# A change to a kernel

A Trainium2 kernel in Tile. Each change is traced through the code before it is run; then its result is given, and at the end why.

## The inputs

From the reference program:

~~~python
D_MODEL = 1024
BATCH = 1
SEQ = 256
DEPTH = 1
MEM_TOKENS = 256
GRID_W = 64
Q_BLOCK = 128
ROPE_THETA = 10000.0
A_HEADS = 8
A_KV_HEADS = 2
A_GROUP = A_HEADS // A_KV_HEADS
A_HEAD_DIM = D_MODEL // 16
D_A = A_HEADS * A_HEAD_DIM
B_HEADS = 4
B_HEAD_DIM = D_MODEL // 16
B_VDIM = 2 * B_HEAD_DIM
D_B = B_HEADS * B_VDIM
D_MIX = D_A + D_B
A_Q_COLS = A_HEADS * A_HEAD_DIM
A_KV_COLS = A_KV_HEADS * A_HEAD_DIM
B_QK_COLS = B_HEADS * 2 * B_HEAD_DIM
B_V_COLS = B_HEADS * B_VDIM
D_IN_PROJ = A_Q_COLS + 2 * A_KV_COLS + 2 * B_QK_COLS + B_V_COLS
IN_SPLITS = (A_Q_COLS,
             A_Q_COLS + A_KV_COLS,
             A_Q_COLS + 2 * A_KV_COLS,
             A_Q_COLS + 2 * A_KV_COLS + B_QK_COLS,
             A_Q_COLS + 2 * A_KV_COLS + 2 * B_QK_COLS)
MEM_HEADS = 4
MEM_HEAD_DIM = D_MODEL // MEM_HEADS
N_EXPERTS = 32
TOP_K = 4
D_FF = D_MODEL
SWIGLU_LIMIT = 7.0
SWIGLU_ALPHA = 1.702
DEEPNORM_ALPHA = (2.0 * DEPTH) ** 0.25
LN_EPS = 1e-5
RMS_EPS = 1e-6
def setup_inputs(seed: int = 0) -> dict:
    key = jax.random.key(seed)
    ks = jax.random.split(key, 32)
    L, D, E, F = DEPTH, D_MODEL, N_EXPERTS, D_FF
    def nrm(k, shape, std):
        return std * jax.random.normal(k, shape, jnp.float32)
    def gain(k, shape):
        return 1.0 + nrm(k, shape, 0.02)
    return {
        'x': nrm(ks[0], (BATCH, SEQ, D), 1.0),
        'mem': nrm(ks[1], (BATCH, MEM_TOKENS, D), 1.0),
        'w_in': nrm(ks[2], (L, D, D_IN_PROJ), D ** -0.5),
        'a_q_norm': gain(ks[3], (L, A_HEAD_DIM)),
        'a_k_norm': gain(ks[4], (L, A_HEAD_DIM)),
        'b_lambda_q1': nrm(ks[5], (L, B_HEAD_DIM), 0.1),
        'b_lambda_k1': nrm(ks[6], (L, B_HEAD_DIM), 0.1),
        'b_lambda_q2': nrm(ks[7], (L, B_HEAD_DIM), 0.1),
        'b_lambda_k2': nrm(ks[8], (L, B_HEAD_DIM), 0.1),
        'b_subln': gain(ks[9], (L, B_VDIM)),
        'w_mix_out': nrm(ks[10], (L, D_MIX, D), D_MIX ** -0.5 * DEEPNORM_BETA),
        'ln1_g': gain(ks[11], (L, D)),
        'ln1_b': nrm(ks[12], (L, D), 0.02),
        'w_mem_q': nrm(ks[13], (L, D, D), D ** -0.5),
        'w_mem_kv': nrm(ks[14], (L, D, 2 * D), D ** -0.5),
        'w_mem_out': nrm(ks[15], (L, D, D), D ** -0.5 * DEEPNORM_BETA),
        'ln2_g': gain(ks[16], (L, D)),
        'ln2_b': nrm(ks[17], (L, D), 0.02),
        'w_router': nrm(ks[18], (L, D, E), D ** -0.5),
        'b_router': nrm(ks[19], (L, E), 0.01),
        'w_e_gate': nrm(ks[20], (L, E, D, F), D ** -0.5),
        'b_e_gate': nrm(ks[21], (L, E, F), 0.02),
        'w_e_up': nrm(ks[22], (L, E, D, F), D ** -0.5),
        'b_e_up': nrm(ks[23], (L, E, F), 0.02),
        'w_e_down': nrm(ks[24], (L, E, F, D), F ** -0.5 * DEEPNORM_BETA),
        'b_e_down': nrm(ks[25], (L, E, D), 0.02),
        'ln3_g': gain(ks[26], (L, D)),
        'ln3_b': nrm(ks[27], (L, D), 0.02),
    }
def setup_inputs(seed=0):
    import zlib
    import numpy as np
    out = dict(_drawn_inputs(seed))
    spreads = {}
    factors = {'a_q_norm': 8.0,
     'a_k_norm': 8.0,
     'b_lambda_q1': 8.0,
     'b_subln': 5.462,
     'b_router': 3.294,
     'b_e_gate': 8.0,
     'b_e_up': 8.0,
     'b_e_down': 6.496,
     'ln3_g': 2.801,
     'ln3_b': 3.118}
    for name, (base, spread) in spreads.items():
        noise = np.random.default_rng([zlib.crc32(name.encode()), seed]).standard_normal(out[name].shape)
        drawn = base * np.exp(spread * noise) if base else spread * noise
        out[name] = jnp.asarray(drawn.astype(out[name].dtype))
    for name, factor in factors.items():
        out[name] = (out[name] * factor).astype(out[name].dtype)
    return out
~~~

## The kernel

This version passes the check below. Parts that the changes do not touch are left out, as marked.

~~~python
import math
from contextlib import ExitStack
import numpy as np
import concourse.bass as bass
import concourse.tile as tile
from concourse import mybir
from concourse.bass import ds
from concourse._compat import with_exitstack
F32 = mybir.dt.float32
F32R = mybir.dt.float32r
BF = mybir.dt.bfloat16
I32 = mybir.dt.int32
U32 = mybir.dt.uint32
AF = mybir.ActivationFunctionType
OP = mybir.AluOpType
# ... lines 16 to 18 left out
D = 1024
# ... lines 20 to 25 left out
LIMIT = 7.0
SWI = 1.702
GRID_W = 64
THETA = 10000.0
NSTATIC = 2
SCAP = 64
CAPS = [192, 128, 96, 96, 96, 96] + [64] * 10 + [32] * 14
# ... lines 33 to 43 stand in the diff
    t = np.arange(NTOK)
    def cs(pos, dim):
        inv = np.float32(THETA) ** (-np.arange(0, dim, 2, dtype=np.float32) / np.float32(dim))
        ang = pos.astype(np.float32)[:, None] * inv.astype(np.float32)[None, :]
        return np.cos(ang).astype(np.float32), np.sin(ang).astype(np.float32)
    cr, sr = cs(t // GRID_W, 32)
    cc, sc = cs(t % GRID_W, 32)
    cb, sb = cs(t, 64)
    tab = np.concatenate([cr, cr, cc, cc, -sr, sr, -sc, sc, cb, cb, -sb, sb], axis=1)
    return np.ascontiguousarray(tab.astype(np.float32))
def jobs_of(cap):
    out, base = [], 0
    while cap - base >= 64:
        out.append((base, 64))
        base += 64
    if cap > base:
        out.append((base, cap - base))
    return out
@with_exitstack
def layer(ctx, tc, a, out):
    nc = tc.nc
# ... lines 65 to 120 stand in the diff
    w_kv = a["w_mem_kv"][0]
    L_mk = [half_loads(w_kv, 0), half_loads(w_kv, 512)]
    L_mv = [half_loads(w_kv, 1024)]
    L_mix = [half_loads(a["w_mix_out"][0], 0), half_loads(a["w_mix_out"][0], 512)]
    L_mv.append(half_loads(w_kv, 1536))
    L_q = [half_loads(a["w_mem_q"][0], 0), half_loads(a["w_mem_q"][0], 512)]
    L_o = [half_loads(a["w_mem_out"][0], 0), half_loads(a["w_mem_out"][0], 512)]
# ... lines 128 to 131 left out
    def expert_loads(get_e):
        res = []
        for j, v in enumerate((wg_v, wu_v, wd_v)):
            for i in range(4):
                def src(v=v, i=i):
# ... lines 137 to 140 left out
                res.append(add_load(src, 2))
        return res
    L_e = []
    for e in range(NSTATIC):
        L_e.append(expert_loads(lambda e=e: e))
    for r in ORDER:
        box = {}
        def get_e(r=r, box=box):
            if "v" not in box:
                box["v"] = nc.values_load(ids_i[0:1, r:r + 1], engines=[SP], min_val=0, max_val=NE - 1)
            return box["v"]
        L_e.append(expert_loads(get_e))
    ident = cst.tile([128, 128], F32)
# ... lines 154 to 172 stand in the diff
    gk = core.tile([128, 64], F32)
    nc.scalar.dma_start(gq, a["a_q_norm"].to_broadcast([128, 64]))
    nc.scalar.dma_start(gk, a["a_k_norm"].to_broadcast([128, 64]))
    lams = core.tile([128, 4, 64], F32)
    for i, n in enumerate(("b_lambda_q1", "b_lambda_k1", "b_lambda_q2", "b_lambda_k2")):
        nc.scalar.dma_start(lams[:, i, :], a[n].to_broadcast([128, 64]))
    rows = core.tile([40, 128], F32)
    for i, n in enumerate(("ln1_g", "ln1_b", "ln2_g", "ln2_b")):
        nc.scalar.dma_start(rows[8 * i:8 * i + 8, :], a[n].rearrange("o (k p) -> (o k) p", p=128))
    nc.scalar.dma_start(rows[32:33, :], a["b_subln"])
    wr = cst.tile([128, 8, NE], F32)
# ... lines 184 to 196 stand in the diff
    eps_rms = cst.tile([128, 1], F32)
    V.memset(eps_rms, RMS_EPS)
    iota = cst.tile([128, 256], F32)
    G.iota(iota, pattern=[[1, 256]], base=-64, channel_multiplier=0, allow_small_or_imprecise_dtypes=True)
    tri = cst.tile([128, 2, 256], BF)
    G.memset(tri, 1.0)
    for c in range(2):
        G.affine_select(tri[:, c, :], tri[:, c, :], pattern=[[1, 256]], compare_op=OP.is_gt, fill=0.0,
                        base=-128 * c, channel_multiplier=-1)
    for c in range(2):
        G.affine_select(tri[:, c, :], tri[:, c, :], pattern=[[1, 256]], compare_op=OP.not_equal, fill=512.0,
                        base=-128 * c, channel_multiplier=-1)
# ... lines 209 to 211 left out
    for j in range(3):
        G.iota(ecol[32 * j:32 * j + 32, :], pattern=[[0, 1]], base=0, channel_multiplier=1,
# ... lines 214 to 217 left out
    V.scalar_tensor_tensor(keyc0, capc, 64.0, ecol, op0=OP.mult, op1=OP.add)
    sub512 = cst.tile([96, 1], F32)
    V.tensor_scalar(sub512, capc, 512.0, None, op0=OP.add)
    erow = cst.tile([96, NE], F32)
    G.iota(erow, pattern=[[1, NE]], base=0, channel_multiplier=0, allow_small_or_imprecise_dtypes=True)
# ... lines 223 to 230 left out
    while r0 < NE:
        cap = CAPS[r0] if r0 < len(CAPS) else 0
        r1 = r0
        while r1 < NE and (CAPS[r1] if r1 < len(CAPS) else 0) == cap:
# ... lines 235 to 241 left out
    V.tensor_reduce(nlam[:, 0:2], lprod, axis=AX.X, op=OP.add)
    S.activation(nlam[:, 0:2], nlam[:, 0:2], AF.Exp)
# ... lines 244 to 254 left out
    def transposes(dst, src, evac, bk_):
        for k0 in range(0, 8, 2):
            p = bk_()
            pv = p.rearrange("p (k t) -> p k t", k=2)
            for k in range(2):
                for c in range(2):
                    T.transpose(pv[:, k, 128 * c:128 * c + 128], src[:, c, 128 * (k0 + k):128 * (k0 + k) + 128], ident)
            evac(dst, pv, k0)
    def put(dst, sl, pv):
        S.copy(dst[0][:, sl, :], pv)
# ... lines 265 to 285 stand in the diff
        return act.tile([128, 512], F32, name="t512", tag="t512", bufs=T512)
    def rope(ps, ct, st, nh, hd, dst, perm8=False):
        v = ps.rearrange("p (h d) -> p h d", d=64)
        cosb = ct[:, None, :].to_broadcast([128, nh, 64])
        tc_ = t512()
        V.tensor_tensor(tc_[:, 0:nh * 64].rearrange("p (h d) -> p h d", d=64), v, cosb, op=OP.mult)
        ts_ = t512()
        half = hd // 2
        nr = 64 // hd
        if nr == 1:
            x = ps.rearrange("p (h t i) -> p h t i", t=2, i=half)
# ... lines 297 to 300 left out
        else:
            x = ps.rearrange("p (h r t i) -> p h r t i", r=nr, t=2, i=half)
            d = ts_[:, 0:nh * 64].rearrange("p (h r t i) -> p h r t i", r=nr, t=2, i=half)
            sv = st.rearrange("p (r t i) -> p r t i", r=nr, t=2)
            for t in range(2):
                V.tensor_tensor(d[:, :, :, t, :], x[:, :, :, 1 - t, :],
                                sv[:, None, :, t, :].to_broadcast([128, nh, nr, half]), op=OP.mult)
        if perm8:
            f = lambda t: t.rearrange("p (g j d) -> p g j d", g=2, d=64)
# ... lines 310 to 322 stand in the diff
    G.memset(kTB[64:128, :, 0, :], 0.0)
    G.memset(kTB[0:64, :, 1, :], 0.0)
    ssq = act.tile([128, 2, 10], F32)
# ... lines 326 to 344 stand in the diff
        S.activation(sq, pq[c], AF.Square)
        V.tensor_reduce(ssq[:, c, 0:8], sq.rearrange("p (h d) -> p h d", d=64), axis=AX.X, op=OP.add)
        sk = tmp(128, "sk")
        S.activation(sk, pkv[c][:, 0:128], AF.Square)
        V.tensor_reduce(ssq[:, c, 8:10], sk.rearrange("p (h d) -> p h d", d=64), axis=AX.X, op=OP.add)
    qA, kA = [], []
    for c in range(2):
        q = t512()
        rope(pq[c], tabq[:, c, 0:64], tabq[:, c, 64:128], 8, 32, q, True)
        k = tmp(128, "kro")
        rope(pkv[c][:, 0:128], tabk[:, c, 0:64], tabk[:, c, 64:128], 2, 32, k)
        S.copy(vA[:, c, :], pkv[c][:, 128:256])
        qA.append(q)
        kA.append(k)
    S.activation(rst, ssq, AF.Sqrt, bias=eps_rms, scale=1.0 / 64)
# ... lines 360 to 362 left out
    for c in range(2):
        kn = tmp(128, "kn")
        V.tensor_tensor(kn.rearrange("p (h d) -> p h d", d=64), kA[c].rearrange("p (h d) -> p h d", d=64),
                        rst[:, c, 8:10].unsqueeze(2).to_broadcast([128, 2, 64]), op=OP.mult)
        kA[c] = kn
    p = bank()
    for c in range(2):
        T.transpose(p[:, 128 * c:128 * c + 128], kA[c], ident)
    S.copy(kTA[0:64, 0, :], p[0:64, 0:256])
    S.copy(kTA[64:128, 1, :], p[64:128, 0:256])
    for j0 in range(0, 4, 2):
        p = bank()
        pv = p.rearrange("p (j t) -> p j t", j=2)
        for j in range(2):
            for c in range(2):
                T.transpose(pv[:, j, 128 * c:128 * c + 128],
                            qA[c][:, 128 * (j0 + j):128 * (j0 + j) + 128], ident)
        V.tensor_copy(qTA[:, j0:j0 + 2, :], pv)
    def softmax_parts(p, nsc, scale_aps, scale_imm):
        mx = tmp(2, "mx", 4)
        V.tensor_reduce(mx, p.rearrange("p (h s) -> p h s", h=2), axis=AX.X, op=OP.max)
# ... lines 384 to 386 left out
        for i in range(2):
            if scale_aps is not None:
# ... lines 389 to 392 left out
            S.activation(e[:, 256 * i:256 * i + 256], p[:, 256 * i:256 * i + 256], AF.Exp, bias=nb[:, i:i + 1],
                         scale=scale_aps[i] if scale_aps is not None else scale_imm, accum_out=sm[:, i:i + 1])
# ... lines 395 to 397 left out
    def transpose_p(parts):
        p = bank()
        pv = p.rearrange("p (k t) -> p k t", k=2)
        for c in range(2):
            for k in range(2):
                T.transpose(pv[:, k, 128 * c:128 * c + 128], parts[c][:, 128 * k:128 * k + 128], ident)
        pt = act.tile([128, 2, NTOK], F32, name="pt", tag="pt", bufs=PTS)
# ... lines 405 to 411 stand in the diff
        for c in range(2):
            p = bank()
            T.matmul(p, qTA[:, j, 128 * c:128 * c + 128], kTA.rearrange("p h t -> p (h t)"), start=True, stop=True)
            e, rs = softmax_parts(p, nsq[:, c, j:j + 5:4], [scq[:, c, j:j + 1], scq[:, c, j + 4:j + 5]], None)
            for i in range(2):
                V.tensor_scalar(e[:, 256 * i:256 * i + 256], e[:, 256 * i:256 * i + 256], rs[:, i:i + 1], None, op0=OP.mult)
            pr.append(e)
        for i in range(2):
            PT[j + 4 * i] = transpose_p([pr[0][:, 256 * i:256 * i + 256], pr[1][:, 256 * i:256 * i + 256]])
        if j % 2:
            for i in (j // 2, j // 2 + 2):
                p = bank()
# ... lines 424 to 427 left out
                                 PT[2 * i + u][:, k, :], start=(k == 0), stop=(k == 1))
                put(OT, slice(i, i + 1), p[:, 0:256].unsqueeze(1))
    p = bank()
    T.transpose(p[:, 0:33], rows[0:33, :], ident[0:33, 0:33])
    cols = act.tile([128, 33], F32)
    V.tensor_copy(cols, p[:, 0:33])
    g08 = act.tile([128, 1], F32)
# ... lines 435 to 444 stand in the diff
        done(2)
    for j0 in range(0, 4, 2):
        p = bank()
        pv = p.rearrange("p (j t) -> p j t", j=2)
        for j in range(2):
            for c in range(2):
                T.transpose(pv[:, j, 128 * c:128 * c + 128], bq[c][:, 128 * (j0 + j):128 * (j0 + j) + 128], ident)
        V.tensor_copy(qTB[:, j0:j0 + 2, :], pv)
    for j0 in range(0, 4, 2):
        p = bank()
        pv = p.rearrange("p (j t) -> p j t", j=2)
        for j in range(2):
            for c in range(2):
# ... lines 458 to 471 stand in the diff
        for c in range(2):
            p = bank()
            T.matmul(p, qTB[:, hh, 128 * c:128 * c + 128], kTB[:, hh].rearrange("p h t -> p (h t)"), start=True, stop=True)
            e, rs = softmax_parts(p, None, None, 0.125)
            lr = tmp(1, "lr", 4)
            V.tensor_scalar(lr, rs[:, 1:2], lam, None, op0=OP.mult)
            V.tensor_scalar(e[:, 256:512], e[:, 256:512], lr, None, op0=OP.mult)
            V.scalar_tensor_tensor(e[:, 0:256], e[:, 0:256], rs[:, 0:1], e[:, 256:512], op0=OP.mult, op1=OP.subtract)
            pr.append(e)
        PTB.append(transpose_p([pr[0][:, 0:256], pr[1][:, 0:256]]))
    sB = act.tile([128, 2, 4], F32)
    ob = []
    for c in range(2):
        p = bank()
# ... lines 486 to 490 left out
        S.activation(sq, p, AF.Square)
        V.tensor_reduce(sB[:, c, :], sq.rearrange("p (h d) -> p h d", d=128), axis=AX.X, op=OP.add)
        ob.append(p)
    S.activation(sB, sB, AF.Sqrt, bias=eps_rms, scale=1.0 / 128)
    V.reciprocal(sB, sB)
    onat = []
    for c in range(2):
# ... lines 498 to 500 left out
        onat.append(o)
    for j0 in range(0, 4, 2):
        p = bank()
        pv = p.rearrange("p (j t) -> p j t", j=2)
        for j in range(2):
            for c in range(2):
                T.transpose(pv[:, j, 128 * c:128 * c + 128], onat[c][:, 128 * (j0 + j):128 * (j0 + j) + 128], ident)
# ... lines 508 to 532 stand in the diff
            for h in range(2):
                V.scalar_tensor_tensor(r[:, 512 * h:512 * h + 512], base[c][:, 512 * h:512 * h + 512], ALPHA,
                                       ps_of(c, h), op0=OP.mult, op1=OP.add)
                V.bn_stats(st[:, h, :], r[:, 512 * h:512 * h + 512])
            mv = act.tile([128, 2], F32, name="mv", tag="mv", bufs=2)
            V.bn_aggr(mv, st)
            sd = act.tile([128, 1], F32, name="sd", tag="sd", bufs=2)
            S.activation(sd, mv[:, 1:2], AF.Sqrt, bias=eps_ln)
            V.reciprocal(sd, sd)
            V.tensor_scalar(r, r, mv[:, 0:1], sd, op0=OP.subtract, op1=OP.mult)
            zs.append(r)
        return zs
# ... lines 545 to 554 stand in the diff
    def zT(dst, zs, gi):
        for k0 in range(0, 8, 2):
            p = bank()
            pv = p.rearrange("p (k t) -> p k t", k=2)
            for k in range(2):
                for c in range(2):
                    T.transpose(pv[:, k, 128 * c:128 * c + 128], zs[c][:, 128 * (k0 + k):128 * (k0 + k) + 128], ident)
            for k in range(2):
                kk = k0 + k
                gc_, bc_ = cols[:, gi + kk:gi + kk + 1], cols[:, gi + 8 + kk:gi + 9 + kk]
                if isinstance(dst, list):
                    t = act.tile([128, 256], F32, name="zt", tag="zt", bufs=2)
                    V.tensor_scalar(t, pv[:, k, :], gc_, bc_, op0=OP.mult, op1=OP.add)
                    S.copy(dst[0][:, kk, :], t)
                    V.tensor_tensor(dst[1][:, kk, :], t, dst[0].bitcast(F32)[:, kk, :], op=OP.subtract)
                elif k:
# ... lines 571 to 602 stand in the diff
    for x_, n in enumerate(("b_e_gate", "b_e_up")):
        b = b3[x_]
        o = keep.tile([96, D], BF, name=n + "3")
        G.tensor_copy(o, b)
        G.tensor_tensor(b, b, o, op=OP.subtract)
        G.tensor_copy(o[32:64, :], b[32:64, :])
        G.tensor_copy(o[64:96, :], b[64:96, :])
        G.tensor_tensor(b[64:96, :], b[64:96, :], o[64:96, :], op=OP.subtract)
# ... lines 611 to 617 stand in the diff
            p = bank()
            for i in range(2):
                for k in range(2):
                    jb = 2 * (2 * hp + i) + k
                    T.matmul(p[:, 256 * i:256 * i + 256], QTM[:, jb, 128 * c:128 * c + 128], KTM[:, jb, :],
                             start=(k == 0), stop=(k == 1))
# ... lines 624 to 626 left out
            pr.append(e)
        for i in range(2):
            h = 2 * hp + i
            pt = transpose_p([pr[0][:, 256 * i:256 * i + 256], pr[1][:, 256 * i:256 * i + 256]])
            p = bank()
            for b in range(2):
                for k in range(2):
                    T.matmul(p[:, 256 * b:256 * b + 256], VM[:, k, 256 * h + 128 * b:256 * h + 128 * b + 128],
# ... lines 635 to 645 stand in the diff
        e_.tensor_tensor(t, z2[c], lnb[:, 0, :], op=OP.mult)
        e_.tensor_tensor(x2[:, c, :].rearrange("t (k p) -> t p k", k=8), t.rearrange("t (p k) -> t p k", k=8),
                         lnb[:, 1, :].rearrange("t (p k) -> t p k", k=8), op=OP.add)
    lt = bank()
    for k in range(8):
        T.matmul(lt[0:NE, 0:NTOK], wr[:, k, :], X2T[:, k, :], start=(k == 0), stop=(k == 7))
    lts = t512()[0:NE, 0:NTOK]
    S.activation(lts, lt[0:NE, 0:NTOK], AF.Identity, bias=br)
    lg = bank()
    for c in range(2):
        T.transpose(lg[:, NE * c:NE * c + NE], lts[:, 128 * c:128 * c + 128], ident[0:NE, 0:NE])
# ... lines 657 to 667 left out
    G.iota(er128, pattern=[[1, NE]], base=0, channel_multiplier=0, allow_small_or_imprecise_dtypes=True)
# ... lines 669 to 672 left out
    V.tensor_reduce(mask, hit, axis=AX.X, op=OP.add)
# ... lines 674 to 677 left out
    V.tensor_tensor(ex, lgs, mx8[:, :, 0:1].to_broadcast([128, 2, NE]), op=OP.subtract)
    S.activation(ex, ex, AF.Exp)
    V.tensor_tensor(ex, ex, mask, op=OP.mult)
    es = late.tile([128, 2], F32)
    V.tensor_reduce(es, ex, axis=AX.X, op=OP.add)
    V.reciprocal(es, es)
    comb = late.tile([128, 2, NE], F32)
    V.tensor_tensor(comb, ex, es.unsqueeze(2).to_broadcast([128, 2, NE]), op=OP.mult)
    pp = bank()
# ... lines 687 to 689 left out
    V.tensor_scalar(posT, pp[0:NE, 0:NTOK], sub512[0:NE, :], None, op0=OP.subtract)
    pc = bank()
# ... lines 692 to 695 left out
    keyc = keep.tile([96, 1], F32)
    V.tensor_scalar(keyc, pc[0:96, 0:1], keyc0, None, op0=OP.subtract)
    keyr = late.tile([96, NE], F32)
    V.tensor_tensor(keyr, pc[0:96, 8:8 + NE], keyr0, op=OP.subtract)
    gtm = late.tile([96, NE], F32)
    rank = late.tile([96, 1], F32)
    V.tensor_scalar(gtm, keyr, keyc, 0.0, op0=OP.is_gt, op1=OP.add, accum_out=rank)
# ... lines 703 to 705 left out
    pi = bank()
    T.matmul(pi[0:1, 0:NE], ecol[0:NE, :], perm[0:NE, 0:NE], start=True, stop=True)
    V.tensor_copy(ids_i, pi[0:1, 0:NE])
    ct_ = bank()
    for c in range(2):
        T.transpose(ct_[0:NE, 128 * c:128 * c + 128], comb[:, c, :], ident)
    combT = keep.tile([128, NTOK], F32)
    G.memset(combT, 0.0)
    S.copy(combT[0:NE, :], ct_[0:NE, 0:NTOK])
    pos = cst.tile([128, 2, NC_], F32)
    cmb = cst.tile([128, 2, NC_], F32)
    for dst, src, eng in ((pos, posT, V.tensor_copy), (cmb, combT, S.copy)):
        p = bank()
        for c in range(2):
# ... lines 720 to 730 stand in the diff
        nc.scalar.dma_start(bd[0:NE, :], a["b_e_down"][0])
        Y = [[bank() for h in range(2)] for c in range(2)]
        for c in range(2):
            for h in range(2):
                T.matmul(Y[c][h], combT[:, 128 * c:128 * c + 128], bd[:, 512 * h:512 * h + 512], start=True, stop=False,
                         skip_group_check=True)
        fl = keep.tile([128, 2, NE], F32)
# ... lines 738 to 740 left out
        kcnt = keep.tile([NE, 1], F32)
        V.tensor_scalar(kcnt, keyc[0:NE, :], ecol[0:NE, :], 1.0 / 64, op0=OP.add, op1=OP.mult)
        pf = bank()
        T.matmul(pf[0:NE, 0:1], perm[0:NE, 0:NE], kcnt, start=True, stop=True)
        T.matmul(pf[0:NE, 1:2], perm[0:NE, 0:NE], ecol[0:NE, :], start=True, stop=True)
        T.transpose(pf[0:NE, 2:3], caprow[0:1, :], ident[0:1, 0:1])
        fcol = keep.tile([NE, 4], F32)
        V.tensor_copy(fcol[:, 0:3], pf[0:NE, 0:3])
        V.tensor_tensor(fcol[:, 3:4], fcol[:, 0:1], fcol[:, 2:3], op=OP.is_gt)
        tri32 = keep.tile([NE, NE], F32)
        G.memset(tri32, 1.0)
        G.affine_select(tri32, tri32, pattern=[[1, NE]], compare_op=OP.is_gt, fill=0.0, base=0, channel_multiplier=-1)
        T.matmul(pf[0:NE, 8:9], tri32, fcol[:, 3:4], start=True, stop=True)
        fpos = keep.tile([NE, 1], F32)
        V.tensor_copy(fpos, pf[0:NE, 8:9])
        wsel = keep.tile([NE, NE], F32)
        V.tensor_scalar(wsel, erow[0:NE, :], fpos, fcol[:, 3:4], op0=OP.is_equal, op1=OP.mult)
        ones32 = keep.tile([NE, 1], F32)
        V.memset(ones32, 1.0)
        pl = bank()
# ... lines 761 to 768 left out
    seq += [(r, jobs_of(CAPS[r]), L_e[NSTATIC + i], 64) for i, r in enumerate(ORDER)]
    groups, slot_of, at = [], {}, 0
    for x, (col, jobs, Ls, _) in enumerate(seq):
        for base, n in jobs:
            if at % n:
                raise AssertionError("slots")
            if at == 0:
                groups.append([])
            groups[-1].append((x, col, base, n, at))
            slot_of[x, base] = (len(groups) - 1, at)
            at = (at + n) % 128
    assert at == 0
    ready = {}
    def gather(g):
        if g >= len(groups) or g in ready:
            return
        oh = moe.tile([128, 2, 128], F32, name="oh")
        oc = moe.tile([128, 2, 128], F32, name="oc")
        for x, col, base, n, s0 in groups[g]:
            off = base if col >= NE else base + 64
            for c in range(2):
# ... lines 790 to 807 stand in the diff
        sc = moe.tile([128, 2, 128], F32, name="sc")
        S.copy(sc, p[:, 0:256].rearrange("p (c n) -> p c n", c=2))
        oa = moe.tile([128, D], F32, name="oa")
        ready[g] = (xgT, sc, oa)
    def scatter(g, last, Y):
        xgT, sc, oa = ready[g]
# ... lines 814 to 816 left out
    def gu(p, col, n, s0, xgT, b3_, ws):
        nb = 128 // n
        w = D // nb
# ... lines 820 to 822 left out
        for k in range(8):
            for t in range(nb):
                T.matmul(p[n * t:n * t + n, 0:w], xgT[:, k, s0:s0 + n], ws[k // 2][:, k % 2, w * t:w * t + w],
# ... lines 826 to 829 left out
    for x, (col, jobs, Ls, _) in enumerate(seq):
        wgs = [get(i) for i in Ls[0:4]]
        ts = []
        for base, n in jobs:
            g, s0 = slot_of[x, base]
            gather(g)
            p = pbank()
            pv = gu(p, col, n, s0, ready[g][0], bg3, wgs)
            w = pv.shape[1]
            gc = moe.tile([128, 512], F32, name="gc", bufs=3)
            V.tensor_scalar(gc[:, 0:w], pv, LIMIT, None, op0=OP.min)
            sg = moe.tile([128, 512], F32, name="sg")
            S.activation(sg[:, 0:w], gc[:, 0:w], AF.Sigmoid, scale=SWI)
            G.tensor_tensor(gc[:, 0:w], gc[:, 0:w], sg[:, 0:w], op=OP.mult)
            ts.append(gc)
# ... lines 845 to 850 left out
        wus = [get(i) for i in Ls[4:8]]
        hs = []
        for (base, n), gc in zip(jobs, ts):
            g, s0 = slot_of[x, base]
            p = pbank()
            pv = gu(p, col, n, s0, ready[g][0], bu3, wus)
            w = pv.shape[1]
            uc = moe.tile([128, 512], F32, name="uc")
            V.tensor_scalar(uc[:, 0:w], pv, LIMIT, -LIMIT, op0=OP.min, op1=OP.max)
            V.scalar_tensor_tensor(uc[:, 0:w], uc[:, 0:w], 1.0, gc[:, 0:w], op0=OP.add, op1=OP.mult)
            p = pbank()
            for j in range(w // 128):
                T.transpose(p[:, 128 * j:128 * j + 128], uc[:, 128 * j:128 * j + 128], ident)
            hT = moe.tile([128, 4, 128], F32, name="hT", bufs=3)
            S.copy(hT[:, 0:w // 128, :], p[:, 0:w].rearrange("p (j s) -> p j s", j=w // 128))
            hs.append(hT)
        done(4)
        wds = [get(i) for i in Ls[8:12]]
        for (base, n), hT in zip(jobs, hs):
            g, s0 = slot_of[x, base]
            oa = ready[g][2]
            nb = 128 // n
            w = D // nb
            p = pbank()
            for kk in range(8):
                b, j = divmod(kk, 8 // nb)
                for t in range(nb):
                    T.matmul(p[n * t:n * t + n, 0:w], hT[:, j, n * b:n * b + n], wds[kk // 2][:, kk % 2, w * t:w * t + w],
                             start=(kk == 0), stop=(kk == 7), skip_group_check=True)
            for t in range(nb):
                if t % 2:
                    V.tensor_copy(oa[s0:s0 + n, w * t:w * t + w], p[n * t:n * t + n, 0:w])
                else:
                    S.copy(oa[s0:s0 + n, w * t:w * t + w], p[n * t:n * t + n, 0:w])
            filled[g] += n
            if filled[g] == 128:
# ... lines 887 to 893 stand in the diff
        for h in range(2):
            V.scalar_tensor_tensor(
                res[c][:, 512 * h:512 * h + 512].rearrange("t (p k) -> t p k", k=8),
                x2[:, c, :].rearrange("t (k p) -> t p k", k=8)[:, 64 * h:64 * h + 64, :], ALPHA,
                Y[c][h].rearrange("t (p k) -> t p k", k=8), op0=OP.mult, op1=OP.add)
    nov = nc.values_load(flist[0:1, 0:1], min_val=0, max_val=NE)
    fslots = [rtile() for i in range(8)]
    with tc.For_i(0, nov) as i:
# ... lines 902 to 904 left out
        nc.sync.dma_start(fb[0:1, 0, :], a["b_e_gate"][0][ds(ev, 1), :])
        nc.sync.dma_start(fb[0:1, 1, :], a["b_e_up"][0][ds(ev, 1), :])
        on = moe.tile([1, 128], F32, name="on", bufs=1)
        V.memset(on, 1.0)
        cf = moe.tile([128, 2], F32, name="cf", bufs=1)
# ... lines 910 to 914 left out
        for c in range(2):
            for h in range(2):
                p = bank()
                for k in range(4):
                    T.transpose(p[:, 128 * k:128 * k + 128], x2[:, c, 512 * h + 128 * k:512 * h + 128 * k + 128], ident)
                V.tensor_copy(xT[:, c, 4 * h:4 * h + 4, :], p.rearrange("p (k s) -> p k s", k=4))
        def dense(v, lhs, bias, evac):
            ws = []
            for j in range(4):
                wv = fslots[4 + j].rearrange("p (k c) -> p k c", k=2)
                nc.sync.dma_start(wv, v[ds(ev, 1), :, 2 * j:2 * j + 2, :].rearrange("o p k c -> p (o k) c"))
                ws.append(wv)
            for c in range(2):
                for h in range(2):
                    p = pbank()
                    if bias is not None:
                        T.matmul(p, on, fb[0:1, bias, 512 * h:512 * h + 512], start=True, stop=False)
                    for k in range(8):
                        T.matmul(p, lhs[:, c, k, :], ws[k // 2][:, k % 2, 512 * h:512 * h + 512],
                                 start=(k == 0 and bias is None), stop=(k == 7))
                    evac(p, c, h)
        def ev_gate(p, c, h):
            gc = gcf[:, c, h, :]
            V.tensor_scalar(gc, p, LIMIT, None, op0=OP.min)
            sg = moe.tile([128, 512], F32, name="sg")
            S.activation(sg, gc, AF.Sigmoid, scale=SWI)
            V.tensor_tensor(gc, gc, sg, op=OP.mult)
        def ev_up(p, c, h):
            uc = moe.tile([128, 512], F32, name="uc")
            V.tensor_scalar(uc, p, LIMIT, -LIMIT, op0=OP.min, op1=OP.max)
            V.scalar_tensor_tensor(uc, uc, 1.0, gcf[:, c, h, :], op0=OP.add, op1=OP.mult)
            p2 = bank()
            for j in range(4):
                T.transpose(p2[:, 128 * j:128 * j + 128], uc[:, 128 * j:128 * j + 128], ident)
            S.copy(hTf[:, c, 4 * h:4 * h + 4, :], p2.rearrange("p (j s) -> p j s", j=4))
        def ev_down(p, c, h):
            V.scalar_tensor_tensor(res[c][:, 512 * h:512 * h + 512], p, cf[:, c:c + 1], res[c][:, 512 * h:512 * h + 512],
# ... lines 952 to 956 left out
    nc.scalar.dma_start(gb3[:, 0, :], a["ln3_g"].to_broadcast([128, D]))
    nc.scalar.dma_start(gb3[:, 1, :], a["ln3_b"].to_broadcast([128, D]))
    for c in range(2):
        r = res[c]
        st = moe.tile([128, 2, 6], F32, name="st3")
        for h in range(2):
            V.bn_stats(st[:, h, :], r[:, 512 * h:512 * h + 512])
        mv = moe.tile([128, 2], F32, name="mv3")
        V.bn_aggr(mv, st)
        sd = moe.tile([128, 1], F32, name="sd3")
        S.activation(sd, mv[:, 1:2], AF.Sqrt, bias=eps_ln)
        V.reciprocal(sd, sd)
        V.tensor_scalar(r, r, mv[:, 0:1], sd, op0=OP.subtract, op1=OP.mult)
        for h in range(2):
            s = slice(512 * h, 512 * h + 512)
# ... lines 972 to 974 left out
_INS = ['x', 'mem', 'w_in', 'a_q_norm', 'a_k_norm', 'b_lambda_q1', 'b_lambda_k1', 'b_lambda_q2',
        'b_lambda_k2', 'b_subln', 'w_mix_out', 'ln1_g', 'ln1_b', 'w_mem_q', 'w_mem_kv', 'w_mem_out',
        'ln2_g', 'ln2_b', 'w_router', 'b_router', 'w_e_gate', 'b_e_gate', 'w_e_up', 'b_e_up',
        'w_e_down', 'b_e_down', 'ln3_g', 'ln3_b']
def kernel(**inputs):
# ... lines 980 to 983 left out
    for name in _INS:
        v = np.ascontiguousarray(inputs[name])
        arrays[f"in_{name}"] = v
        args[name] = nc.dram_tensor(f"in_{name}", v.shape, mybir.dt.from_np(v.dtype), kind="ExternalInput").ap()
    v = rope_tables()
    arrays["in_tab"] = v
    args["tab"] = nc.dram_tensor("in_tab", v.shape, F32, kind="ExternalInput").ap()
    out = nc.dram_tensor("out_0", (1, NTOK, D), F32, kind="ExternalOutput").ap()
# ... lines 992 to 995 left out
~~~

## The check

Each version is built for the chip and then run in the instruction-level simulator with its race detector on. The run must end, and the outputs must be finite and agree with the reference within bounds. A version can fail by a data race, a semaphore race, a deadlock, NaN or inf, wrong values, a read of memory that it has not written, or a refusal by the build. The simulator fills memory that was never written with NaN and refuses most reads of bytes that still belong to an earlier tile. Tile gives a tile its slot at its first write; tiles of one tag take their slots in the order in which the code first writes them, while other ready work may be reordered; a deadlock over slots is found when the kernel is built. The race detector takes semaphore waits and drains, with what follows from them, as order. Queue order serves between TensorE's matmuls and transposes, except in the row-tile case below; on another engine it does not order a compute instruction's write after an earlier compute instruction's read, whatever the distance. It also counts as data races, when nothing orders them, two engines on one PSUM bank and 32-partition quadrant, reads included; two matmuls from different row tiles of one tiling mode into one bank and quadrant; and two Pool instructions in which different Q7 cores both read or both write the same 16 partitions, the cores being counted from each operand's start partition. A wait on an engine's compute instruction covers its earlier compute instructions. Most reads of SBUF or PSUM bytes last written under another tensor's name are refused, padding included.

## Change 1, to the kernel above

~~~diff
--- before.py
+++ after.py
@@ -33,11 +33,9 @@
 ORDER = [16, 17, 18, 19, 0, 20, 21, 1, 22, 23, 2, 24, 3, 25, 4, 26, 5, 27] + list(range(6, 16)) + [28, 29]
 assert sorted(ORDER) == list(range(NE - NSTATIC))
 NC_ = NE + NSTATIC
-RING = 7
-RING2 = 10
+SLOTS = 19
+RAW = 7
 PA = 3
-BIGS = 8
-HIS = 4
 T512 = 8
 PTS = 5
 def rope_tables():
@@ -65,56 +63,71 @@
     V, S, G, T = nc.vector, nc.scalar, nc.gpsimd, nc.tensor
     cst = ctx.enter_context(tc.tile_pool(name="cst", bufs=1))
     base = (nc.sbuf_base + 31) // 32 * 32
-    ctx.enter_context(nc.sbuf_tensor("arena", [128, 2048 * RING], F32))
-    slots = [nc.alloc_sbuf_tensor_at(f"w{i}", [128, 2048], F32, offset=base + 8192 * i).ap() for i in range(RING)]
-    slots_lo = [nc.alloc_sbuf_tensor_at(f"wlo{i}", [128, 2048], F32R, offset=base + 8192 * i).ap() for i in range(RING)]
+    ctx.enter_context(nc.sbuf_tensor("arena", [128, 2048 * SLOTS], F32))
+    def at(name, cols, dt, off):
+        return nc.alloc_sbuf_tensor_at(name, [128, cols], dt, offset=base + off).ap()
+    SW = [at(f"sw{i}", 2048, F32, 8192 * i) for i in range(SLOTS)]
+    SR = [at(f"sr{i}", 2048, F32R, 8192 * i) for i in range(SLOTS)]
+    SWH = [[at(f"swh{i}_{h}", 1024, F32, 8192 * i + 4096 * h) for h in range(2)] for i in range(SLOTS)]
+    SRH = [[at(f"srh{i}_{h}", 1024, F32R, 8192 * i + 4096 * h) for h in range(2)] for i in range(SLOTS)]
+    free = list(range(SLOTS))
+    def take():
+        return free.pop(0)
+    def give(*ss):
+        free.extend(ss)
     psum = ctx.enter_context(tc.tile_pool(name="psum", bufs=8 - PA, space=PSUM))
     psumA = ctx.enter_context(tc.tile_pool(name="psuma", bufs=PA, space=PSUM))
     def bank():
         return psum.tile([128, 512], F32, name="ps", tag="ps")
     def pbank():
         return psumA.tile([128, 512], F32, name="pa", tag="pa")
-    loads, state = [], {"emitted": 0, "used": 0}
-    free = list(range(RING))
-    def add_load(src, shape):
-        loads.append([src, shape, None])
+    loads, state = [], {"emitted": 0, "used": 0, "raw": RAW}
+    def add_load(src, shape, halves=False):
+        loads.append([src, shape, None, None, halves])
         return len(loads) - 1
     def pump():
-        while state["emitted"] < len(loads):
-            if not free:
-                return
+        while state["emitted"] < len(loads) and free and state["emitted"] - state["used"] < state["raw"]:
             ld = loads[state["emitted"]]
-            ld.append(free.pop(0))
-            w = slots[ld[3]]
+            ld[2] = take()
             src = ld[0]() if callable(ld[0]) else ld[0]
-            wv = w.rearrange("p (k c) -> p k c", k=ld[1])
-            nc.sync.dma_start(wv, src)
-            ld[2] = wv
+            if ld[4]:
+                n = ld[1] // 2
+                for h in range(2):
+                    nc.sync.dma_start(SWH[ld[2]][h].rearrange("p (k c) -> p k c", k=n), src[:, n * h:n * h + n, :])
+            else:
+                nc.sync.dma_start(SW[ld[2]].rearrange("p (k c) -> p k c", k=ld[1]), src)
             state["emitted"] += 1
     def get(i):
         pump()
-        assert loads[i][2] is not None, i
-        return loads[i][2]
+        ld = loads[i]
+        assert ld[2] is not None, (i, free, state)
+        return SW[ld[2]].rearrange("p (k c) -> p k c", k=ld[1])
     def gets(i):
-        wv = get(i)
-        kn = wv.shape[1]
-        hi = hip.tile([128, 2048], F32R, name="hi", tag="hi").rearrange("p (k c) -> p k c", k=kn)
-        lo = slots_lo[loads[i][3]].rearrange("p (k c) -> p k c", k=kn)
+        pump()
+        kn, raw = loads[i][1], loads[i][2]
+        hi = take()
+        loads[i][3] = hi
+        res = []
         for h in range(2):
-            k = slice(h * kn // 2, (h + 1) * kn // 2)
-            S.copy(hi[:, k], wv[:, k])
-            V.tensor_tensor(lo[:, k], wv[:, k], hi.bitcast(F32)[:, k], op=OP.subtract)
-        return hi, lo
+            S.copy(SRH[hi][h], SWH[raw][h])
+            V.tensor_tensor(SRH[raw][h], SWH[raw][h], SRH[hi][h].bitcast(F32), op=OP.subtract)
+            for k in range(kn // 2):
+                c = 2048 // kn
+                res.append([SRH[hi][h][:, c * k:c * k + c], SRH[raw][h][:, c * k:c * k + c]])
+        return res
     def done(n=1):
         for i in range(n):
-            free.append(loads[state["used"]][3])
+            ld = loads[state["used"]]
+            give(ld[2])
+            if ld[3] is not None:
+                give(ld[3])
             state["used"] += 1
     def half_loads(w, c0):
         v = w.rearrange("(k p) c -> p k c", p=128)
-        return [add_load(v[:, 4 * i:4 * i + 4, c0:c0 + 512], 4) for i in range(2)]
+        return [add_load(v[:, 4 * i:4 * i + 4, c0:c0 + 512], 4, True) for i in range(2)]
     w_in = a["w_in"][0]
     L_aq = half_loads(w_in, 0)
-    L_akv = [add_load(w_in.rearrange("(k p) c -> p k c", p=128)[:, :, 512:768], 8)]
+    L_akv = [add_load(w_in.rearrange("(k p) c -> p k c", p=128)[:, :, 512:768], 8, True)]
     L_bq = half_loads(w_in, 768)
     L_bk = half_loads(w_in, 1280)
     L_bv = half_loads(w_in, 1792)
@@ -154,19 +167,16 @@
     G.memset(ident, 1.0)
     G.affine_select(ident, ident, pattern=[[1, 128]], compare_op=OP.is_equal, fill=0.0, base=0, channel_multiplier=-1)
     att = ExitStack()
-    bigp = att.enter_context(tc.tile_pool(name="bigp", bufs=BIGS))
-    hip = att.enter_context(tc.tile_pool(name="hip", bufs=HIS))
     act = att.enter_context(tc.tile_pool(name="act", bufs=1))
     core_stack = ExitStack()
     core = core_stack.enter_context(tc.tile_pool(name="core", bufs=1))
-    def big():
-        return bigp.tile([128, 2048], F32, name="big", tag="big")
-    def load_x():
-        X = big().rearrange("p (c d) -> p c d", c=2)
+    def load_x(sx):
+        X = SW[sx].rearrange("p (c d) -> p c d", c=2)
         for c in range(2):
             nc.sync.dma_start(X[:, c, :], a["x"][0][128 * c:128 * c + 128, :])
         return X
-    X = load_x()
+    s_x = take()
+    X = load_x(s_x)
     tab = core.tile([128, 2, 256], F32)
     nc.scalar.dma_start(tab, a["tab"].rearrange("(c p) d -> p c d", p=128))
     gq = core.tile([128, 64], F32)
@@ -184,13 +194,14 @@
     nc.scalar.dma_start(wr, a["w_router"][0].rearrange("(k p) e -> p k e", p=128))
     br = cst.tile([NE, 1], F32)
     nc.scalar.dma_start(br, a["b_router"].rearrange("o e -> e o"))
-    def ln_rows(g, b):
-        t = big().rearrange("p (c d) -> p c d", c=2)
+    def ln_rows(sl, g, b):
+        t = SW[sl].rearrange("p (c d) -> p c d", c=2)
         nc.scalar.dma_start(t[:, 0, :], a[g].to_broadcast([128, D]))
         nc.scalar.dma_start(t[:, 1, :], a[b].to_broadcast([128, D]))
         return t
+    s_mem = take()
     pump()
-    MEM = big().rearrange("p (c d) -> p c d", c=2)
+    MEM = SW[s_mem].rearrange("p (c d) -> p c d", c=2)
     nc.scalar.dma_start(MEM, a["mem"][0].rearrange("(c p) d -> p c d", p=128))
     eps_ln = cst.tile([128, 1], F32)
     V.memset(eps_ln, LN_EPS)
@@ -265,21 +276,23 @@
         V.tensor_tensor(dst[1][:, sl, :], pv, dst[0].bitcast(F32)[:, sl, :], op=OP.subtract)
     def ev_split(dst, pv, k0):
         put(dst, slice(k0, k0 + 2), pv)
-    def pair():
-        return [bigp.tile([128, 2048], F32R, name="big", tag="big").rearrange("p (k t) -> p k t", k=8)
-                for i in range(2)]
-    XT = pair()
+    def pair(ss):
+        return [SR[i].rearrange("p (k t) -> p k t", k=8) for i in ss]
+    s_xt = [take(), take()]
+    XT = pair(s_xt)
     transposes(XT, X, ev_split, bank)
+    give(s_x)
     def mm3(ps, ah, al, bh, bl, first, last):
         T.matmul(ps, ah, bh, start=first, stop=False)
         T.matmul(ps, al, bh, start=False, stop=False)
         T.matmul(ps, ah, bl, start=False, stop=last)
-    def proj(ps, lhs, wts, n):
-        kk = 0
-        for wh, wl in wts:
-            for k in range(wh.shape[1]):
-                mm3(ps, lhs(0, kk), lhs(1, kk), wh[:, k, 0:n], wl[:, k, 0:n], kk == 0, kk == 7)
-                kk += 1
+    def proj(pss, lhs, wts, n):
+        for kk, (wh, wl) in enumerate(wts):
+            for c, ps in pss:
+                mm3(ps, lhs[0][:, kk, 128 * c:128 * c + 128], lhs[1][:, kk, 128 * c:128 * c + 128],
+                    wh[:, 0:n], wl[:, 0:n], kk == 0, kk == 7)
+    def weights(Ls):
+        return [w for i in Ls for w in gets(i)]
     def tmp(n, nm="tmp", bufs=2):
         return act.tile([128, n], F32, name=nm, tag=nm, bufs=bufs)
     def t512():
@@ -310,13 +323,12 @@
             G.tensor_tensor(dst.rearrange("p (j g d) -> p g j d", g=2, d=64), f(tc_), f(ts_), op=OP.add)
         else:
             G.tensor_tensor(dst, tc_[:, 0:nh * 64], ts_[:, 0:nh * 64], op=OP.add)
-    def xt(c):
-        return lambda i, k: XT[i][:, k, 128 * c:128 * c + 128]
-    qT = big().rearrange("p (g j t) -> p g j t", g=2, j=4)
+    s_qt, s_ktb = take(), take()
+    qT = SW[s_qt].rearrange("p (g j t) -> p g j t", g=2, j=4)
     qTA, qTB = qT[:, 0], qT[:, 1]
     kTA = core.tile([128, 2, NTOK], F32)
     vA = core.tile([128, 2, 128], F32)
-    kTB = big().rearrange("p (j h t) -> p j h t", j=4, h=2)
+    kTB = SW[s_ktb].rearrange("p (j h t) -> p j h t", j=4, h=2)
     vB = core.tile([128, 2, 512], F32)
     G.memset(kTA[64:128, 0, :], 0.0)
     G.memset(kTA[0:64, 1, :], 0.0)
@@ -326,19 +338,11 @@
     rst = act.tile([128, 2, 10], F32)
     scq = act.tile([128, 2, 8], F32)
     nsq = act.tile([128, 2, 8], F32)
-    ws = [gets(i) for i in L_aq]
-    pq = []
-    for c in range(2):
-        p = pbank()
-        proj(p, xt(c), ws, 512)
-        pq.append(p)
+    pq = [pbank() for c in range(2)]
+    proj(list(enumerate(pq)), XT, weights(L_aq), 512)
     done(2)
-    ws = [gets(i) for i in L_akv]
-    pkv = []
-    for c in range(2):
-        p = pbank()
-        proj(p[:, 0:256], xt(c), ws, 256)
-        pkv.append(p)
+    pkv = [pbank()[:, 0:256] for c in range(2)]
+    proj(list(enumerate(pkv)), XT, weights(L_akv), 256)
     done(1)
     for c in range(2):
         sq = t512()
@@ -405,7 +409,8 @@
         V.tensor_copy(pt[:, 0, :], pv[:, 0, :])
         S.copy(pt[:, 1, :], pv[:, 1, :])
         return pt
-    OT = pair()
+    s_ot = [take(), take()]
+    OT = pair(s_ot)
     PT = {}
     for j in range(4):
         pr = []
@@ -435,10 +440,10 @@
     V.tensor_scalar(g08, cols[:, 32:33], 1.0 - LAMBDA_INIT, None, op0=OP.mult)
     bq, bk = [], []
     for L, lst in ((L_bq, bq), (L_bk, bk)):
-        ws = [gets(i) for i in L]
+        ws = weights(L)
         for c in range(2):
             p = pbank()
-            proj(p, xt(c), ws, 512)
+            proj([(c, p)], XT, ws, 512)
             q = t512()
             rope(p, tab[:, c, 128:192], tab[:, c, 192:256], 8, 64, q)
             lst.append(q)
@@ -458,14 +463,17 @@
                 T.transpose(pv[:, j, 128 * c:128 * c + 128], bk[c][:, 128 * (j0 + j):128 * (j0 + j) + 128], ident)
         S.copy(kTB[0:64, j0:j0 + 2, 0, :], pv[0:64])
         V.tensor_copy(kTB[64:128, j0:j0 + 2, 1, :], pv[64:128])
-    ws = [gets(i) for i in L_bv]
+    ws = weights(L_bv)
     for c in range(2):
         p = pbank()
-        proj(p, xt(c), ws, 512)
+        proj([(c, p)], XT, ws, 512)
         S.copy(vB[:, c, :], p)
     done(2)
-    MT = pair()
+    give(*s_xt)
+    s_mt = [take(), take()]
+    MT = pair(s_mt)
     transposes(MT, MEM, ev_split, pbank)
+    give(s_mem)
     PTB = []
     for hh in range(4):
         pr = []
@@ -508,25 +516,27 @@
         sl = slice(4 + j0, 6 + j0)
         S.activation(OT[0][:, sl, :], pv, AF.Copy, scale=g08)
         V.scalar_tensor_tensor(OT[1][:, sl, :], pv, g08, OT[0].bitcast(F32)[:, sl, :], op0=OP.mult, op1=OP.subtract)
+    give(s_qt, s_ktb)
     core_stack.close()
     keep = ctx.enter_context(tc.tile_pool(name="keep", bufs=1, side="right"))
     late = att.enter_context(tc.tile_pool(name="late", bufs=1))
     def projT(dst, src, Ls, jb0, eng):
-        ws = [gets(i) for i in Ls]
+        ws = weights(Ls)
         for j0 in range(0, 4, 2):
             p = pbank()
             for j in range(2):
                 for k in range(8):
-                    wh, wl = [w[:, k % 4, 128 * (j0 + j):128 * (j0 + j) + 128] for w in ws[k // 4]]
+                    wh, wl = [w[:, 128 * (j0 + j):128 * (j0 + j) + 128] for w in ws[k]]
                     mm3(p[:, 256 * j:256 * j + 256], wh, wl, src[0][:, k, :], src[1][:, k, :], k == 0, k == 7)
             eng(dst[:, jb0 + j0:jb0 + j0 + 2, :], p.rearrange("p (j t) -> p j t", j=2))
         done(2)
-    KTM = big().rearrange("p (k t) -> p k t", k=8)
+    s_ktm = take()
+    KTM = SW[s_ktm].rearrange("p (k t) -> p k t", k=8)
     for h in range(2):
         projT(KTM, MT, L_mk[h], 4 * h, S.copy)
-    def resid_ln(base, ps_of, tag):
+    def resid_ln(sl, base, ps_of):
         zs = []
-        rr = big().rearrange("p (c d) -> p c d", c=2)
+        rr = SW[sl].rearrange("p (c d) -> p c d", c=2)
         for c in range(2):
             r = rr[:, c, :]
             st = act.tile([128, 2, 6], F32, name="st", tag="st", bufs=2)
@@ -545,10 +555,10 @@
     def out_proj(Ls, srcT):
         ps = {}
         for h in range(2):
-            ws = [gets(i) for i in Ls[h]]
+            ws = weights(Ls[h])
             for c in range(2):
                 p = pbank()
-                proj(p, lambda i, k: srcT[i][:, k, 128 * c:128 * c + 128], ws, 512)
+                proj([(c, p)], srcT, ws, 512)
                 ps[c, h] = p
             done(2)
         return ps
@@ -571,32 +581,43 @@
                     S.activation(dst[:, kk, :], pv[:, k, :], AF.Identity, bias=bc_, scale=gc_)
                 else:
                     V.tensor_scalar(dst[:, kk, :], pv[:, k, :], gc_, bc_, op0=OP.mult, op1=OP.add)
-    VM = big().rearrange("p (c d) -> p c d", c=2)
+    s_vm = take()
+    VM = SW[s_vm].rearrange("p (c d) -> p c d", c=2)
     def proj_v(h):
-        ws = [gets(i) for i in L_mv[h]]
+        ws = weights(L_mv[h])
         for c in range(2):
             p = pbank()
-            proj(p, lambda i, k: MT[i][:, k, 128 * c:128 * c + 128], ws, 512)
+            proj([(c, p)], MT, ws, 512)
             S.copy(VM[:, c, 512 * h:512 * h + 512], p)
         done(2)
     proj_v(0)
     ps = out_proj(L_mix, OT)
-    X = load_x()
-    z1 = resid_ln([X[:, 0, :], X[:, 1, :]], lambda c, h: ps[c, h], "m")
-    X1T = pair()
+    give(*s_ot)
+    s_x, s_x1 = take(), take()
+    X = load_x(s_x)
+    z1 = resid_ln(s_x1, [X[:, 0, :], X[:, 1, :]], lambda c, h: ps[c, h])
+    give(s_x)
+    s_x1t = [take(), take()]
+    X1T = pair(s_x1t)
     zT(X1T, z1, 0)
-    lnb = ln_rows("ln1_g", "ln1_b")
+    s_ln = take()
+    lnb = ln_rows(s_ln, "ln1_g", "ln1_b")
     X1 = z1
     for c in range(2):
         G.tensor_tensor(X1[c], z1[c], lnb[:, 0, :], op=OP.mult)
         G.tensor_tensor(X1[c], X1[c], lnb[:, 1, :], op=OP.add)
+    give(s_ln)
     proj_v(1)
-    QTM = big().rearrange("p (k t) -> p k t", k=8)
+    give(*s_mt)
+    s_qtm = take()
+    QTM = SW[s_qtm].rearrange("p (k t) -> p k t", k=8)
     for h in range(2):
         projT(QTM, X1T, L_q[h], 4 * h, S.copy)
+    give(*s_x1t)
     b3 = []
-    for n in ("b_e_gate", "b_e_up"):
-        b = big()[0:96, 0:D]
+    s_b3 = take()
+    for x_, n in enumerate(("b_e_gate", "b_e_up")):
+        b = SW[s_b3][0:96, D * x_:D * x_ + D]
         for j in range(3):
             nc.scalar.dma_start(b[32 * j:32 * j + 32, :], a[n][0])
         b3.append(b)
@@ -611,7 +632,9 @@
         G.tensor_copy(o[64:96, :], b[64:96, :])
         b3[x_] = o
     bg3, bu3 = b3
-    OT2 = pair()
+    give(s_b3)
+    s_ot2 = [take(), take()]
+    OT2 = pair(s_ot2)
     for hp in range(2):
         pr = []
         for c in range(2):
@@ -635,11 +658,14 @@
                              pt[:, k, :], start=(k == 0), stop=(k == 1))
             put(OT2, slice(2 * h, 2 * h + 2), p.rearrange("p (b t) -> p b t", b=2))
     ps2 = out_proj(L_o, OT2)
-    z2 = resid_ln(X1, lambda c, h: ps2[c, h], "x")
-    X2T = big().rearrange("p (k t) -> p k t", k=8)
+    give(*s_ot2, s_ktm, s_vm, s_qtm)
+    s_z2, s_x2t, s_ln = take(), take(), take()
+    z2 = resid_ln(s_z2, X1, lambda c, h: ps2[c, h])
+    X2T = SW[s_x2t].rearrange("p (k t) -> p k t", k=8)
     zT(X2T, z2, 16)
-    x2 = keep.tile([128, 2, D], F32)
-    lnb = ln_rows("ln2_g", "ln2_b")
+    s_x2 = take()
+    x2 = SW[s_x2].rearrange("p (c d) -> p c d", c=2)
+    lnb = ln_rows(s_ln, "ln2_g", "ln2_b")
     for c in range(2):
         t = z2[c]
         e_ = V if c == 0 else G
@@ -720,11 +746,9 @@
             T.matmul(p[:, NC_ * c:NC_ * c + NC_], src[0:NE, 128 * c:128 * c + 128], perm[0:NE, :], start=True, stop=True)
         eng(dst, p[:, 0:2 * NC_].rearrange("p (c e) -> p c e", c=2))
     att.close()
-    ring2 = ctx.enter_context(tc.tile_pool(name="ring2", bufs=1, reuse_waits="tile"))
     moe = ctx.enter_context(tc.tile_pool(name="moe", bufs=2, reuse_waits="tile"))
-    for i in range(RING2):
-        free.append(len(slots))
-        slots.append(ring2.tile([128, 2048], F32, name=f"v{i}"))
+    give(s_x1, s_z2, s_x2t, s_ln)
+    state["raw"] = SLOTS
     def finish_routing():
         bd = moe.tile([128, D], F32, name="oa")
         G.memset(bd, 0.0)
@@ -790,18 +814,15 @@
                 G.tensor_scalar(oh[:, c, s0:s0 + n], iota[:, off:off + n], pos[:, c, col:col + 1], None, op0=OP.is_equal)
                 V.tensor_scalar(oc[:, c, s0:s0 + n], iota[:, off:off + n], pos[:, c, col:col + 1], cmb[:, c, col:col + 1],
                                 op0=OP.is_equal, op1=OP.mult)
-        xg = moe.tile([128, D], F32, name="xg", bufs=1)
-        for h in range(2):
-            p = bank()
-            for c in range(2):
-                T.matmul(p, oh[:, c, :], x2[:, c, 512 * h:512 * h + 512], start=(c == 0), stop=(c == 1))
-            S.copy(xg[:, 512 * h:512 * h + 512], p)
         xgT = moe.tile([128, 8, 128], F32, name="xgT")
         for h in range(2):
             p = bank()
             for k in range(4):
-                T.transpose(p[:, 128 * k:128 * k + 128], xg[:, 512 * h + 128 * k:512 * h + 128 * k + 128], ident)
-            V.tensor_copy(xgT[:, 4 * h:4 * h + 4, :], p.rearrange("p (k s) -> p k s", k=4))
+                for c in range(2):
+                    T.matmul(p[:, 128 * k:128 * k + 128], x2[:, c, 512 * h + 128 * k:512 * h + 128 * k + 128], oh[:, c, :],
+                             start=(c == 0), stop=(c == 1))
+            eng = V.tensor_copy if h else S.copy
+            eng(xgT[:, 4 * h:4 * h + 4, :], p.rearrange("p (k s) -> p k s", k=4))
         p = bank()
         for c in range(2):
             T.transpose(p[:, 128 * c:128 * c + 128], oc[:, c, :], ident)
@@ -887,7 +908,7 @@
                 scatter(g, g == len(groups) - 1, Y)
         done(4)
     def rtile():
-        return slots[free.pop(0)]
+        return SW[take()]
     rt = rtile().rearrange("p (c d) -> p c d", c=2)
     res = [rt[:, c, :] for c in range(2)]
     for c in range(2):
~~~

### Trace

1. The hunks in order.
- Constants: `RING`, `RING2`, `BIGS`, `HIS` go; `SLOTS = 19`, `RAW = 7` come. `PA = 3` stays.
- Arena: 19 slots of 8192 bytes, each under several names: `sw{i}` (F32, whole), `sr{i}` (F32R, whole), `swh{i}_{h}` and `srh{i}_{h}` (halves of 4096 bytes). `take` and `give` work on a FIFO list `free`. `pump` is capped by `raw`. `gets` splits by halves into a taken `hi` slot.
- Loads: attention weights get `halves=True`.
- `bigp` and `hip` are removed; `X`, `MEM` and `ln_rows` move to `SW` slots.
- `pair` uses `SR`; `proj` loops `kk` outside and `c` inside.
- `qT` and `kTB` move to `SW`.
- `pq` and `pkv`: both PSUM tiles of tag `pa` are opened, then one `proj` call fills them.
- `OT`, `MT`, `KTM`, `VM`, `QTM`, `X1T`, `b3`, `OT2`, `X2T`, `x2` move to slots, with `give` calls.
- `ring2` is removed; `state["raw"] = SLOTS`.
- `gather`: `xg` is removed and `xgT` comes from matmuls directly.
- `rtile` returns `SW[take()]`.

2. Space. The arena is 19 × 8192 = 155,648 bytes. Before, the attention phase held 7 + 8 + 4 = 19 such buffers, so their number is unchanged. In the expert phase the old code held 7 + 10 slots plus `x2` (8192) in `keep` plus `xg` (4096): 151,552 bytes. The new figure is 155,648, a growth of 4096. The sizes of `cst` are partly left out, so the total cannot be formed.

3. Does `take()` ever meet an empty list? At the start `s_x`=0, `s_mem`=1, `pump` takes 2 to 8 for loads 0 to 6, `s_xt`=9,10, slot 0 is given back, `s_qt`=11, `s_ktb`=12. `gets(0)` takes 13 and `gets(1)` takes 14. `done(2)` returns 2, 13, 3, 14. The `L_akv` call pumps 15 and 16 and takes hi 17. Counting held slots with 7 raw and 2 hi: during `L_bq` the long-lived ones are mem, 2 xt, qt, ktb, 2 ot = 7, total 16. During `out_proj(L_mix)`: 2 ot, 2 mt, ktm, vm = 6, total 15. During `proj_v(1)`: 2 mt, ktm, vm, x1, 2 x1t = 7, total 16. During `out_proj(L_o)`: ktm, vm, x1, qtm, 2 ot2 = 6. All stay under 19.

4. Expert phase. After `give(s_x1, s_z2, s_x2t, s_ln)` only `s_x2` is held, so 18 slots rotate. An expert needs 12 loads in three groups of 4, each followed by `done(4)`, and `get` pumps first, so the assert holds. After the last `done`, 18 are free; `rt` and the 8 `fslots` need 9.

5. Names: who writes the bytes before each read? For halved loads the DMA writes `SWH[raw][h]`. `S.copy(SRH[hi][h], SWH[raw][h])` reads that name. `V.tensor_tensor(SRH[raw][h], SWH[raw][h], SRH[hi][h].bitcast(F32))` reads both under their writers' names and rewrites the raw half as `srh`. The matmuls read `SRH`. With half-sized tensors, half 1 is still `swh` while half 0 becomes `srh`. For `kn`=4, `c`=512 and two k per half fill 1024 columns; for `L_akv`, `kn`=8, `c`=256 and four k per half also fill 1024. `weights` gives 8 entries in k order. Expert loads use `add_load(src, 2)` without halves, write `SW` and read `SW`. `XT`, `OT`, `MT`, `X1T`, `OT2` are written and read as `SR`. The names agree.

6. Early `give`. `s_x` is given after `transposes`, `s_xt` after the `L_bv` projection, `s_mem` after `MT`, `s_ot` after `out_proj(L_mix)`, `s_mt` after `proj_v(1)`, `s_x1` after `resid_ln(s_z2, X1, ...)`. Each follows the last traced read. Whether Tile orders a rewrite under another alias after those reads depends on address tracking in the builder; this remains an open risk and is not settled here.

7. `b3`. Both biases share one slot, columns 0:1024 and 1024:2048, partitions 0:96, all filled by three DMAs each. The Pool instructions on them keep their partition ranges.

8. PSUM tag `pa`, three slots. `pq = [pbank() for c in range(2)]` takes slots A and B at `kk`=0. Then `pkv = [pbank()[:, 0:256] for c in range(2)]` needs two more: `pkv[0]` takes slot C, and `pkv[1]` must wait until `pq[0]` or `pq[1]` is released. A tile is released after all its accessors.

9. Readers of `pq[0]`: `S.activation(sq, pq[c], AF.Square)` and `rope(pq[c], ...)`. Do these depend on `pkv[1]`? Their data inputs are `pq[0]`, `tabq` and fresh `t512` tiles. In the `t512` tag, `sq` for c=0 and c=1 come first, then `tc_` and `ts_` of the `pq[0]` rope, which is the first rope. `sq` for c=1 reads `pq[1]`, not `pkv`. The eight `t512` slots cover `sq0`, `sq1`, `tc_`, `ts_` and `q`. `sk` is a separate tag. So the release of `pq[0]` is reachable without `pkv[1]`, provided ready work may be moved ahead, which Tile allows.

10. Does the new interleave close a cycle? The old code also had four live `pa` tiles, but finished `pkv[0]` before touching `pkv[1]`. Now at `kk`=0 the order is three matmuls into `pkv[0]`, then three into `pkv[1]`. If TensorE keeps that order, `pkv[0]` is incomplete until `pkv[1]` has a slot. Then `S.activation(sk, pkv[0][:, 0:128], ...)` is delayed, but the readers of `pq[0]` in step 9 do not need it. The reduce into `ssq[:, 0, 0:8]` releases `sq0` and precedes the `sk` reduce. On the vector engine the `pq[0]` rope must run before the `ssq[:, 0, 8:10]` reduce that is traced earlier; the scheduler already had to run it before the `ssq[:, 1, 8:10]` reduce, and no dependency edge forbids either. No cycle of slots is found.

11. Accumulation in `proj`. `pq[0]` and `pq[1]` are separate live tiles, hence separate banks, so `start` at `kk`=0 on one does not clear the other's written-bits.

12. New `gather`. The stationary operand `x2[:, c, ...]` is 128 tokens by 128 features, the moving operand `oh[:, c, :]` is 128 tokens by 128 slots, so the output is feature by slot, the layout the old transpose gave for the same columns. In one bank, k=0 runs start then accumulate, and only then does k=1 start. The Trainium skill page "PSUM — Partial Sum Buffer" says a first matmul clears bits and not data, so finished columns survive. One engine reads each bank: `S.copy` for h=0, `V.tensor_copy` for h=1. Groups fill all 128 columns of `oh` by `assert at == 0`.

13. `x2` is written as `SW[s_x2]` in full for both c and never given back, so the final residual and the fallback loop still read valid bytes.

14. Weighing. No certain fault is found. The possible ones are a slot deadlock at `pkv[1]` (steps 8 to 10), an overflow from 4096 more bytes, and an unordered reuse across aliases. The riskiest new access is the first matmul into `pkv[1]`; it is closed by `rope(pq[c], ...)` for c=0 needing nothing from `pkv`. The forecast is a pass.

Verdict before the run: it passes the check (chance of passing: 66 in 100).

### Result

The version passed the check.

## Why change 1 passed

A near version read memory that it had not written, or went out of bounds:

~~~text
RuntimeError: Attempt to read data for sbuf tensor swh2_0_100 (id: 49) accessed memory that's potentially conflicting with
  - sw2_60 (line 68, id: 9)
~~~

From that version to this one:

~~~diff
--- before.py
+++ after.py
@@ -83,6 +83,6 @@
         return psumA.tile([128, 512], F32, name="pa", tag="pa")
     loads, state = [], {"emitted": 0, "used": 0, "raw": RAW}
-    def add_load(src, shape):
-        loads.append([src, shape, None, None])
+    def add_load(src, shape, halves=False):
+        loads.append([src, shape, None, None, halves])
         return len(loads) - 1
     def pump():
@@ -91,5 +91,10 @@
             ld[2] = take()
             src = ld[0]() if callable(ld[0]) else ld[0]
-            nc.sync.dma_start(SW[ld[2]].rearrange("p (k c) -> p k c", k=ld[1]), src)
+            if ld[4]:
+                n = ld[1] // 2
+                for h in range(2):
+                    nc.sync.dma_start(SWH[ld[2]][h].rearrange("p (k c) -> p k c", k=n), src[:, n * h:n * h + n, :])
+            else:
+                nc.sync.dma_start(SW[ld[2]].rearrange("p (k c) -> p k c", k=ld[1]), src)
             state["emitted"] += 1
     def get(i):
@@ -120,8 +125,8 @@
     def half_loads(w, c0):
         v = w.rearrange("(k p) c -> p k c", p=128)
-        return [add_load(v[:, 4 * i:4 * i + 4, c0:c0 + 512], 4) for i in range(2)]
+        return [add_load(v[:, 4 * i:4 * i + 4, c0:c0 + 512], 4, True) for i in range(2)]
     w_in = a["w_in"][0]
     L_aq = half_loads(w_in, 0)
-    L_akv = [add_load(w_in.rearrange("(k p) c -> p k c", p=128)[:, :, 512:768], 8)]
+    L_akv = [add_load(w_in.rearrange("(k p) c -> p k c", p=128)[:, :, 512:768], 8, True)]
     L_bq = half_loads(w_in, 768)
     L_bk = half_loads(w_in, 1280)
~~~

The arena gives the same bytes several names, and the check refuses most reads of bytes last written under another tensor's name. The weakest place is `gets`, which reads `SWH[raw][h]` in `S.copy(SRH[hi][h], SWH[raw][h])` and in the subtract after it. The DMA must therefore write under `swh`. The branch `if ld[4]:` in `pump` does so with `nc.sync.dma_start(SWH[ld[2]][h]...)`, and `half_loads` and `L_akv`, the loads that reach `gets`, pass `True`. Expert loads keep `halves=False` and are written and read as `SW`.

The near version lacked the branch and loaded everything through `SW[ld[2]]`. Its message names a read of `swh2_0` in conflict with `sw2`. Slot 2 holds the first load, since `s_x` takes 0 and `s_mem` takes 1, so the reader is likely the first `S.copy` of `gets` on `L_aq`. The bytes held the loaded weights; only the name differed. The rule comes from the check and the message. In the kernel before the change, `gets` read `wv`, the view that the DMA wrote.

The run also shows no `pa` slot deadlock: `rope(pq[c], ...)` for c=0 needs nothing from `pkv`. A chip run is not run.

The trace in hindsight. The forecast was right. Step 5 decided it, matching writer and reader names in `gets`. Step 14 ranked `pkv[1]` as the riskiest access; the near run points to the names instead. Step 3 holds: `give(s_x)` precedes `s_qt`, so at the `L_akv` call `free` begins 15, 16, 17, 18, 0, its slot numbers are right, and the totals 16, 15, 16 stand on a recount. Steps 2, 4, 9 and 12 rested partly on left-out lines. The pass settles, for the checker, the space doubt, the `pa` deadlock and the alias ordering left open in step 6.

To carry over. When a change lays several tensor names over the same SBUF bytes, list for each read the name under which those bytes were last written, DMA loads included, and require the two names to match.
